# A change to a kernel

A Trainium2 kernel in raw Bass. Each change is traced through the code before it is run; then its result is given, and at the end why.

## The inputs

From the reference program:

~~~python
D_MODEL = 2048
BATCH = 1
SEQ = 256
DEPTH = 2
CHUNK = 64
NORM_EPS = 1e-6
NEG_INF = -1e30
A_HEADS = 16
A_KV_HEADS = 4
A_GROUP = A_HEADS // A_KV_HEADS
A_HEAD_DIM = 64
A_WINDOW = 128
A_WIN_CHUNKS = A_WINDOW // CHUNK
A_BAND = A_WIN_CHUNKS * CHUNK
REL_BUCKETS = 32
REL_MAX_DIST = 128
B_HEADS = 8
B_KEY_DIM = 128
B_VAL_DIM = 128
B_CONV = 4
LRU_WIDTH = D_MODEL
LRU_BLOCKS = 8
LRU_BLOCK_W = LRU_WIDTH // LRU_BLOCKS
LRU_C = 8.0
LRU_CONV = 4
D_FF = 4 * D_MODEL
N_EVEN = (DEPTH + 1) // 2
N_ODD = DEPTH // 2
A_Q = A_HEADS * A_HEAD_DIM
A_KV = A_KV_HEADS * A_HEAD_DIM
B_QK = B_HEADS * B_KEY_DIM
B_V = B_HEADS * B_VAL_DIM
B_CONV_CH = 2 * B_QK + B_V
EVEN_SPLITS = (A_Q, A_KV, A_KV, B_CONV_CH, B_V, B_HEADS, B_HEADS)
EVEN_IN = sum(EVEN_SPLITS)
EVEN_MIX = A_Q + B_V
kernel_name = 'hybrid_swa_gdn_rglru_block'
~~~

The reference program's inputs, by name, type and shape:

~~~text
x: float32 [1, 256, 2048]
norm_g: float32 [2, 4, 2048]
w_in_even: float32 [1, 2048, 5648]
w_out_even: float32 [1, 2048, 2048]
attn_sinks: float32 [1, 16]
rel_bias: float32 [32, 16]
gdn_conv_w: float32 [1, 4, 3072]
gdn_a_log: float32 [1, 8]
gdn_dt_bias: float32 [1, 8]
gdn_norm_g: float32 [1, 128]
w_in_odd: float32 [1, 2048, 4096]
w_out_odd: float32 [1, 2048, 2048]
rec_conv_w: float32 [1, 4, 2048]
rec_conv_b: float32 [1, 2048]
lru_gate_w: float32 [1, 2, 8, 256, 256]
lru_gate_b: float32 [1, 2, 2048]
lru_lambda: float32 [1, 2048]
w_up: float32 [2, 2048, 8192]
w_down: float32 [2, 8192, 2048]
~~~

## The kernel

This version passes the check below. Parts that the changes do not touch are left out, as marked.

~~~python
from contextlib import ExitStack
import concourse.bass as bass
from concourse import mybir
import numpy as np
ALU = mybir.AluOpType
ACT = mybir.ActivationFunctionType
AXX = mybir.AxisListType.X
F32 = mybir.dt.float32
F32R = mybir.dt.float32r
P = 128
T = 256
D = 2048
KT = D // P
EPS = 1e-6
NEG = -1e30
HEADS_A, KV_HEADS, DH = 16, 4, 64
HEADS_B = 8
C = 128
NCH = T // C
# ... lines 20 to 22 left out
PAIR = 2
BW = 512
SLOTS = 4
BT = BW // P
EVEN_QKV, EVEN_GATE, EVEN_ATT = 6, 2, 3
PP_IN = D // (P * PAIR)
# ... lines 29 to 39 left out
COL_GN = COL_CONVB + 4 * 24
COL_RCW = COL_GN + 1
COL_RCB = COL_RCW + 4 * KT
COL_GB = COL_RCB + KT
# ... lines 44 to 68 left out
def trunk(nc, x_d, stream_d, ba_d, cols_d, rows_d, rel_bias_d, const_d, onehot_d, out_d):
    bias_rows_d = nc.dram_tensor("bias_rows", (P, HEADS_A, REL), F32).ap()
    with ExitStack() as ctx:
        def sb(name, shape, dt=F32, where=ctx):
            return where.enter_context(nc.sbuf_tensor(name, shape, dt))
        sems = {}
        def S(name):
            if name not in sems:
                sems[name] = ctx.enter_context(nc.semaphore(name))
            return sems[name]
        ps = ctx.enter_context(nc.psum_tensor("ps", [P, 8, 512], F32))
# ... lines 80 to 83 left out
        xs = sb("xs", [P, KT, 2, T], F32R)
# ... lines 85 to 87 left out
        r_pre = sb("r_pre", [P, T])
# ... lines 89 to 92 left out
        def g_col(layer, which, k):
            c0 = COL_G + (layer * 4 + which) * KT
# ... lines 95 to 100 left out
        ba_w = sb("ba_w", [P, KT, 16], where=even)
        ba_s = sb("ba_s", [P, KT, 2, 16], F32R, where=even)
# ... lines 103 to 121 left out
        with ExitStack() as tmp:
# ... lines 123 to 125 left out
            bias = sb("bias", [P, HEADS_A, T], where=tmp)
# ... lines 127 to 133 left out
        with ExitStack() as tmp:
            xb = sb("xb", [P, KT, T], where=tmp)
            xbs = sb("xbs", [P, KT, 2, T], F32R, where=tmp)
            zpo = sb("zpo", [P, BT, T + 3], where=tmp)
            gt = sb("gt", [P, 2, BT, T], where=tmp)
            th = sb("th", [P, 2, 2, T], where=tmp)
            av = sb("av", [P, 2, 2, T], where=tmp)
            qv = sb("qv", [P, 2, 2, T], where=tmp)
            hv = sb("hv", [P, BT, T], where=tmp)
            ge = sb("ge", [P, BT, T], where=tmp)
            lc = sb("lc", [P, 8, KT], where=tmp)
        with ExitStack() as tmp:
            hid = sb("hid", [P, HT, 2, T], F32R, where=tmp)
            y = sb("y", [P, KT, T], where=tmp)
            ev = sb("ev", [P, BT, T], where=tmp)
        def MT4(c, h):
            return kb[:, :, :].rearrange("p h (c t) -> p (h c) t", c=NCH)[:, HG * c + h]
        UPS = {"up00": 0, "up01": 1, "up10": 2, "up11": 3}
        SECOND = {"down01": 0, "down11": 1}
        block = ctx.enter_context(nc.Block())
        starts, pair0, block0 = {}, 0, 0
        for name, blocks, pairs in (("even_in", 11, PAIRS_EVEN_IN), ("even_out", 4, PAIRS_OUT),
                                    ("up00", UP_BLOCKS, UP_BLOCKS * PP_IN), ("down00", 4, 4 * PP_DOWN),
                                    ("up01", UP_BLOCKS, UP_BLOCKS * PP_IN), ("down01", 4, 4 * PP_DOWN),
                                    ("odd_x", 4, 4 * PP_IN), ("odd_g", 12, 4 * (2 + PP_IN)),
                                    ("odd_out", 4, PAIRS_OUT),
                                    ("up10", UP_BLOCKS, UP_BLOCKS * PP_IN), ("down10", 4, 4 * PP_DOWN),
                                    ("up11", UP_BLOCKS, UP_BLOCKS * PP_IN), ("down11", 4, 4 * PP_DOWN)):
            starts[name] = (pair0, block0)
            pair0 += pairs
            block0 += blocks
        assert pair0 == TOTAL_PAIRS and all(p % SLOTS == 0 for p, _ in starts.values())
        class Chain:
            def __init__(self, eng, sem):
                self.eng, self.sem, self.n = eng, sem, 0
            def link(self, ins):
                ins.then_inc(self.sem, 1)
                self.n = self.n + 1
                self.eng.wait_ge(self.sem, self.n)
        def fori(eng, chain, count, per, body):
            n0 = chain.n
            with eng.Fori(0, count) as i:
                chain.n = n0 + i * per
                body(i)
            made = chain.n - (n0 + i * per) if False else per
            chain.n = n0 + count * made
        def rep(ap, n):
            return ap.unsqueeze(len(ap.shape)).to_broadcast(list(ap.shape) + [n])
        def tokens(ap):
            return ap.unsqueeze(1).to_broadcast([P, BT, T])
        def tiles(buf, i, n=BT):
            return buf[:, n * i:n * i + n] if isinstance(i, int) else buf[:, bass.ds(n * i, n)]
        def one(buf, i):
            return buf[:, i] if isinstance(i, int) else buf[:, bass.ds(i, 1)].rearrange("p o t -> p (o t)")
        def col(i):
            return cols[:, i:i + 1] if isinstance(i, int) else cols[:, bass.ds(i, 1)]
        def chunked(ap):
            return ap.rearrange("p h (c t) -> p c h t", c=NCH)
        STATS = {"even_pre": 0, "even_post": 1, "mlp0_pre": 2, "mlp0_post": 3,
                 "odd_pre": 4, "odd_post": 5, "mlp1_pre": 6, "mlp1_post": 7}
        PRES = {"even": 0, "mlp0": 1, "odd": 2, "mlp1": 3}
        LAYER = {"even": 0, "mlp0": 0, "odd": 1, "mlp1": 1}
        WHICH = {"even": 0, "mlp0": 2, "odd": 0, "mlp1": 2}
        lam = cols[:, COL_LAM:COL_LAM + KT]
        @block.sync
        def _(sp):
# ... lines 200 to 203 left out
            with sp.Fori(1, TOTAL_PAIRS // SLOTS) as q:
                for i in range(SLOTS):
                    sp.wait_ge(S("lo_ready"), SLOTS * (q - 1) + i + 1)
                    sp.dma_start(raw[:, i], stream_d[bass.ds(SLOTS * q + i, 1)].rearrange("o p n -> (o p) n")
                                 ).then_inc(S(f"raw_in{i}"), 16)
            for i in range(4):
                sp.wait_ge(S("x_ready"), 3 * KT + 4 * i + 4)
# ... lines 211 to 213 left out
        def _(pool):
# ... lines 215 to 251 left out
            pool.dma_start(bias[:, :, :], skew).then_inc(S("bias_in"), 16)
# ... lines 253 to 255 left out
        def _(act):
            chain = Chain(act, S("act_chain"))
            ACTIVATE = nc.scalar.activation
            def split(q, i):
                s = i % SLOTS
                act.wait_ge(S(f"raw_in{s}"), 16 * (q + i // SLOTS) + 16)
                act.wait_ge(S("slots_free"), SLOTS * q + i + 1)
                ACTIVATE(wH[:, s], raw[:, s].rearrange("p (k n) -> p k n", k=PAIR), ACT.Copy
                         ).then_inc(S("hi_ready"), 1)
            def splits(q, i, a, b):
                for k in range(a, b):
                    split(q, i + SLOTS + k)
            def copy_low(q, done, B, s):
                act.wait_ge(S("slots_free"), SLOTS * q + done + SLOTS)
                ACTIVATE(lowp[:, s], ps[:, 4 * s:4 * s + 4, T:2 * T], ACT.Copy).then_inc(S("low_copied"), 1)
# ... lines 271 to 286 left out
            def operand(name):
                n = PRES[name]
                for k in range(KT):
# ... lines 290 to 292 left out
                    else:
                        act.wait_ge(S("x_ready"), KT * (n - 1) + k + 1)
# ... lines 295 to 325 left out
            ACTIVATE(ba_s[:, :, 0, :], ba_w[:, :, :], ACT.Copy).then_inc(S("baH_ready"), 1)
# ... lines 327 to 331 left out
            ACTIVATE(tok[:, 2, 0:2], ps[:, 1, 0:2], ACT.Sqrt, scale=1.0 / D, bias=eps_col).then_inc(S("ba_std"), 1)
# ... lines 333 to 337 left out
            ACTIVATE(qkr[:, :, :], ps[:, 2, 0:32].rearrange("p (c n) -> p c n", c=2), ACT.Sqrt, bias=eps_col
# ... lines 339 to 347 left out
            for g in range(2):
# ... lines 349 to 354 left out
                for l in range(LEVELS):
                    for c in range(NCH) if l > 0 else ():
                        act.wait_ge(S("p_ready"), 2 * (LEVELS * g + l) + c + 1)
                        ACTIVATE(dec[:, c], ps[:, c, :].rearrange("p (h t) -> p h t", h=HG), ACT.Copy
                                 ).then_inc(S("px_ready"), 1)
                act.wait_ge(S("vn0_ready"), g + 1)
                ACTIVATE(dec[:, 0], ps[:, 6, :].rearrange("p (h t) -> p h t", h=HG), ACT.Copy).then_inc(S("vn_copied"), 1)
                ACTIVATE(kbe[:, :, :], ps[:, 7, :].rearrange("p (h t) -> p h t", h=HG), ACT.Copy, scale=-1.0
                         ).then_inc(S("wt_copied"), 1)
                act.wait_ge(S("st_ready"), g + 1)
                ACTIVATE(st[:, :, :], ps[:, 0, :].rearrange("p (h t) -> p h t", h=HG), ACT.Copy).then_inc(S("st_copied"), 1)
                act.wait_ge(S("vn1_ready"), g + 1)
                ACTIVATE(dec[:, 1], ps[:, 1, :].rearrange("p (h t) -> p h t", h=HG), ACT.Copy).then_inc(S("vn_copied"), 1)
# ... lines 368 to 371 left out
                ACTIVATE(At[:, :, :, :], ps[:, 4:6, :].rearrange("p c (h t) -> p c h t", h=HG), ACT.Sqrt,
                         scale=1.0 / C, bias=eps_col).then_inc(S("o_std"), 1)
                act.wait_ge(S("o_gated"), g + 1)
                for h in range(HG):
                    ACTIVATE(xs[:, 8 + HG * g + h, 0, :].rearrange("p (c t) -> p c t", c=NCH), XT[:, :, h, :],
                             ACT.Copy, scale=cols[:, COL_GN:COL_GN + 1]).then_inc(S("msH_ready"), 1)
            act.wait_ge(S("brow_mm"), 1)
            ACTIVATE(brow[:, :], ps[0:HEADS_A, 0, 0:REL], ACT.Copy).then_inc(S("brow_ready"), 1)
            act.wait_ge(S("vt_mm"), 1)
            ACTIVATE(vtok[:, :, :], ps[:, 1, :].rearrange("p (c n) -> p c n", c=NCH), ACT.Copy).then_inc(S("vtok_ready"), 1)
            for kv in range(KV_HEADS):
                act.wait_ge(S("max_ready"), kv + 1)
                for hh in range(4):
                    for c in range(NCH):
                        a, n = (0, C) if c == 0 else (C, 2 * C)
                        u = 4 * c + hh
                        ACTIVATE(sc[:, hh, a:a + n], sc[:, hh, a:a + n], ACT.Exp, bias=sm[:, 1, u:u + 1],
                                 accum_out=sm[:, 2, u:u + 1]).then_inc(S("exp_done"), 1)
                ACTIVATE(sm[:, 3, :], sm[:, 4, :], ACT.Exp).then_inc(S("exp_done"), 1)
                act.wait_ge(S("pt_mm"), 4 * kv + 4)
                ACTIVATE(pT[:, :, :], ps[:, 0:4, 0:3 * C], ACT.Copy).then_inc(S("pt_ready"), 1)
                for i in range(2):
                    act.wait_ge(S("att_o"), 2 * kv + i + 1)
                    ACTIVATE(xs[:, 2 * kv + i, 0, :], ps[:, 4 + i, 0:T], ACT.Copy).then_inc(S("aH_ready"), 1)
# ... lines 396 to 405 stand in the diff
                            act.wait_ge(S("y_ready"), 4 * SECOND[phase] + b + 1)
                        else:
                            act.wait_ge(S("sets_free"), starts[phase][1] + b + 3)
                        square(name + "_post", b, y[:, 4 * b:4 * b + 4])
                if squares:
                    std(name + "_post", r_post, 0)
            def up_phase(phase, name):
                q0, B0 = starts[phase][0] // SLOTS, starts[phase][1]
                n0 = UPS[phase] * UP_BLOCKS
                def block_(b, s):
                    splits(q0 + 2 * b, 0, 0, PP_IN)
                    copy_low(q0 + 2 * b, PP_IN, 0, s)
                    if isinstance(b, int) and b == 0 and UPS[phase] % 2 == 0:
                        std(name + "_pre", r_pre, 1 - s)
                    act.wait_ge(S("relu_done"), n0 + b + 1)
                    ACTIVATE(tiles(hid, b)[:, :, 0, :], ev[:, :, :], ACT.Copy).then_inc(S("hidH"), 1)
                s0 = B0 % 2
                block_(0, s0)
                block_(1, 1 - s0)
                def two_(i):
                    for u in range(2):
                        block_(2 * i + 2 + u, (s0 + u) % 2)
                fori(act, chain, UP_BLOCKS // 2 - 1, 0, two_)
            def phase_args(phase):
                return starts[phase][0] // SLOTS, starts[phase][1] % 2
            out_phase("even_out", "even", PP_IN, *phase_args("even_out"))
            def mlp(l, name, ends):
                operand(name)
                up_phase(f"up{l}0", name)
                out_phase(f"down{l}0", name, PP_DOWN, *phase_args(f"down{l}0"), squares=False)
                up_phase(f"up{l}1", name)
                out_phase(f"down{l}1", name, PP_DOWN, *phase_args(f"down{l}1"), ends=ends)
            mlp(0, "mlp0", False)
# ... lines 439 to 487 stand in the diff
            chain = Chain(dve, S("dve_chain"))
            link = chain.link
            V = nc.vector
            nc.vector.memset(eps_col, EPS).then_inc(S("eps_ready"), 1)
            dve.sem_inc(S("slots_free"), SLOTS)
            dve.sem_inc(S("sets_free"), 2)
            nc.vector.memset(zp[:, :, 0:3], 0.0)
            def split(q, i):
                s = i % SLOTS
                dve.wait_ge(S("hi_ready"), SLOTS * q + i + 1)
                V.tensor_tensor(wL[:, s], raw[:, s].rearrange("p (k n) -> p k n", k=PAIR), wH[:, s].bitcast(F32),
                                ALU.subtract).then_inc(S("lo_ready"), 1)
            def splits(q, i, a, b):
                for k in range(a, b):
                    split(q, i + SLOTS + k)
            def add_parts(out, B, s):
                dve.wait_ge(S("low_copied"), B + 1)
                V.tensor_tensor(out, ps[:, 4 * s:4 * s + 4, 0:T], lowp[:, s], ALU.add).then_inc(S("sets_free"), 1)
                dve.wait_ge(S("sets_free"), B + 3)
            def rstd(name, buf):
                dve.wait_ge(S("std_ready"), STATS[name] + 1)
                link(V.reciprocal(buf[:, :], buf[:, :]))
            def operand(name, k):
                dve.wait_ge(S("xH_ready"), KT * PRES[name] + k + 1)
                V.scalar_tensor_tensor(out=xs[:, k, 1, :], in0=x[:, k, :], scalar=g_col(LAYER[name], WHICH[name], k),
                                       in1=xs[:, k, 0, :].bitcast(F32), op0=ALU.mult, op1=ALU.subtract
                                       ).then_inc(S("xL_ready"), 1)
            def post(name, following):
                rstd(name + "_post", r_post)
                for k in range(0, KT + 2, 2):
                    if k < KT:
                        link(V.tensor_tensor(y[:, k:k + 2], y[:, k:k + 2],
                                             r_post[:, :].unsqueeze(1).to_broadcast([P, 2, T]), ALU.mult))
                        for j in range(k, k + 2):
                            V.scalar_tensor_tensor(out=x[:, j, :], in0=y[:, j, :],
                                                   scalar=g_col(LAYER[name], WHICH[name] + 1, j),
                                                   in1=x[:, j, :], op0=ALU.mult, op1=ALU.add
                                                   ).then_inc(S("x_ready"), 1)
# ... lines 526 to 533 stand in the diff
                        if tap == 0 and bias_col is None:
                            last = V.tensor_scalar(out[:, j], src, w, None, ALU.mult)
                        elif tap == 0:
                            last = V.tensor_scalar(out[:, j], src, w, col(bias_col + k0 + j), ALU.mult, ALU.add)
                        else:
                            last = V.scalar_tensor_tensor(out=out[:, j], in0=src, scalar=w, in1=out[:, j],
                                                          op0=ALU.mult, op1=ALU.add)
                    if tap < 3:
                        link(last)
                return last
            def log1p(w_, z, p, e, out):
# ... lines 545 to 549 left out
                for k in (13, 11, 9, 7, 5, 3):
                    link(V.scalar_tensor_tensor(out=p, in0=p, scalar=1.0 / k, in1=z, op0=ALU.add, op1=ALU.mult))
                link(V.scalar_tensor_tensor(out=p, in0=p, scalar=1.0, in1=w_, op0=ALU.add, op1=ALU.mult))
                link(V.tensor_scalar(out, p, 2.0, None, ALU.mult))
            for k in range(KT):
# ... lines 555 to 557 left out
            def even_block(b, q, s):
                splits(q, 0, 0, PP_IN)
                if not isinstance(b, int) or b < EVEN_QKV:
                    add_parts(zp[:, :, 3:3 + T], b, s)
                    if isinstance(b, int) and b == 0:
                        rstd("even_pre", r_pre)
                    link(V.tensor_tensor(zp[:, :, 3:3 + T], zp[:, :, 3:3 + T], tokens(r_pre[:, :]), ALU.mult))
                    if not isinstance(b, int) or b > 0:
                        dve.wait_ge(S("silu_done"), b)
                    convolve(zp, cv, lambda tap: COL_CONVB + tap * 24, 4 * b).then_inc(S("preact_ready"), 1)
                elif b < EVEN_QKV + EVEN_GATE:
                    dve.wait_ge(S("silu_done"), b)
                    add_parts(cv[:, :, :], b, s)
                    V.tensor_tensor(cv[:, :, :], cv[:, :, :], tokens(r_pre[:, :]), ALU.mult
                                    ).then_inc(S("preact_ready"), 1)
                else:
                    part = att[:, 4 * (b - 8):4 * (b - 8) + 4]
                    add_parts(part, b, s)
                    link(V.tensor_tensor(part, part, tokens(r_pre[:, :]), ALU.mult))
# ... lines 577 to 582 left out
            fori(dve, chain, 2, 2 * 4, two)
# ... lines 584 to 586 left out
            dve.sem_inc(S("even_in_done"), 1)
            dve.wait_ge(S("baH_ready"), 1)
            V.tensor_tensor(ba_s[:, :, 1, :], ba_w[:, :, :], ba_s[:, :, 0, :].bitcast(F32), ALU.subtract
# ... lines 590 to 620 left out
            V.tensor_tensor(tok[:, 15, :], ps[:, 3, 16:32], tok[:, 14, :], ALU.subtract).then_inc(S("gam_ready"), 1)
# ... lines 622 to 625 left out
            for g in range(2):
# ... lines 627 to 632 left out
                for c in range(NCH):
                    for h in range(HG):
                        last = V.tensor_scalar(dec[:, c, h], ps[:, 4 + h, 256 + C * c:256 + C * c + C],
                                               tok[:, 14, 8 * c + HG * g + h:8 * c + HG * g + h + 1], 0.0,
                                               ALU.subtract, ALU.min)
                last.then_inc(S("diff_ready"), 1)
# ... lines 639 to 656 left out
                V.tensor_tensor(XT[:, :, :, :].rearrange("p c h t -> p (c h) t"), eye,
                                kb[:, :, :].rearrange("p h (c t) -> p (h c) t", c=NCH), ALU.subtract
                                ).then_inc(S("xt0_ready"), 1)
                for c in range(NCH):
                    dve.wait_ge(S("p_ready"), 2 * LEVELS * g + c + 1)
                    V.tensor_tensor(X[:, c], ident.unsqueeze(1).to_broadcast([P, HG, C]), bank(c), ALU.subtract
                                    ).then_inc(S("inv_ready"), 1)
                for l in range(1, LEVELS):
                    for c in range(NCH):
                        dve.wait_ge(S("u_ready"), 2 * ((LEVELS - 1) * g + l - 1) + c + 1)
                        V.tensor_tensor(X[:, c], X[:, c], bank(2 + c), ALU.subtract)
                        V.tensor_tensor(XT[:, c], XT[:, c], bank(4 + c), ALU.subtract).then_inc(S("inv_ready"), 1)
# ... lines 669 to 674 left out
                for h in range(HG):
                    dve.wait_ge(S("msH_ready"), HG * g + h + 1)
                    k = 8 + HG * g + h
                    last = V.scalar_tensor_tensor(out=xs[:, k, 1, :].rearrange("p (c t) -> p c t", c=NCH),
                                                  in0=XT[:, :, h, :], scalar=cols[:, COL_GN:COL_GN + 1],
                                                  in1=xs[:, k, 0, :].rearrange("p (c t) -> p c t", c=NCH).bitcast(F32),
                                                  op0=ALU.mult, op1=ALU.subtract)
                link(last)
            dve.sem_inc(S("gdn_done"), 1)
            dve.wait_ge(S("bias_in"), 16)
            V.memset(bias[:, :, 0:DH], NEG)
            V.memset(bias[0:DH, :, 3 * DH:4 * DH], NEG)
            link(V.memset(bias[DH:P, :, DH:2 * DH], NEG))
            dve.wait_ge(S("rows_a_in"), 16)
            for kv in range(KV_HEADS):
# ... lines 690 to 693 left out
                V.scalar_tensor_tensor(out=sc[:, :, 0:C], in0=ps[:, 0:4, 0:C], scalar=float(DH) ** -0.5,
                                       in1=bias[:, hs, C:2 * C], op0=ALU.mult, op1=ALU.add)
                link(V.scalar_tensor_tensor(out=sc[:, :, C:3 * C], in0=ps[:, 0:4, C:3 * C], scalar=float(DH) ** -0.5,
                                            in1=bias[:, hs, :], op0=ALU.mult, op1=ALU.add))
# ... lines 698 to 703 left out
                V.tensor_tensor(v2(4), v2(1), sink, ALU.add).then_inc(S("max_ready"), 1)
                dve.wait_ge(S("exp_done"), 9 * kv + 9)
                link(V.tensor_tensor(sm[:, 5, :], sm[:, 2, :], sm[:, 3, :], ALU.add))
                link(V.reciprocal(sm[:, 5, :], sm[:, 5, :]))
                V.tensor_tensor(sc[:, :, 0:C], sc[:, :, 0:C], rep(sm[:, 5, 0:4], C), ALU.mult)
                V.tensor_tensor(sc[:, :, C:3 * C], sc[:, :, C:3 * C], rep(sm[:, 5, 4:8], 2 * C), ALU.mult
                                ).then_inc(S("probs"), 1)
                for i in range(2):
                    dve.wait_ge(S("aH_ready"), 2 * kv + i + 1)
# ... lines 713 to 723 stand in the diff
                        V.tensor_tensor(dst, dst, ev[:, :, :], ALU.add).then_inc(S("y_ready"), 1)
                        dve.wait_ge(S("y_ready"), 4 * SECOND[phase] + b + 1)
            def up_phase(phase, name):
                q0, B0 = starts[phase][0] // SLOTS, starts[phase][1]
                n0 = UPS[phase] * UP_BLOCKS
                def block_(b, s):
                    splits(q0 + 2 * b, 0, 0, PP_IN)
                    add_parts(ev[:, :, :], B0 + b, s)
                    if isinstance(b, int) and b == 0 and UPS[phase] % 2 == 0:
                        rstd(name + "_pre", r_pre)
                    link(V.tensor_tensor(ev[:, :, :], ev[:, :, :], tokens(r_pre[:, :]), ALU.mult))
# ... lines 735 to 737 left out
                    V.tensor_tensor(tiles(hid, b)[:, :, 1, :], ev[:, :, :], tiles(hid, b)[:, :, 0, :].bitcast(F32),
                                    ALU.subtract).then_inc(S("hidL"), 1)
                s0 = B0 % 2
                block_(0, s0)
                block_(1, 1 - s0)
                def two_(i):
                    for u in range(2):
                        block_(2 * i + 2 + u, (s0 + u) % 2)
                fori(dve, chain, UP_BLOCKS // 2 - 1, 2, two_)
            def mlp(l, name, following):
                up_phase(f"up{l}0", name)
                out_phase(f"down{l}0", PP_DOWN)
                up_phase(f"up{l}1", name)
                out_phase(f"down{l}1", PP_DOWN, part=1, ends=following is None)
                post(name, following)
            out_phase("even_out", PP_IN)
            post("even", "mlp0")
            mlp(0, "mlp0", "odd")
            V.memset(zpo[:, :, 0:3], 0.0)
            link(V.tensor_scalar(lc[:, 3, :], lam, -1.0, None, ALU.mult))
            V.tensor_tensor(lc[:, 4, :], lc[:, 3, :], lam, ALU.max).then_inc(S("lam_abs"), 1)
            dve.wait_ge(S("lam_exp"), 1)
            log1p(lc[:, 2, :], lc[:, 6, :], lc[:, 7, :], lc[:, 5, :], lc[:, 4, :])
# ... lines 761 to 813 stand in the diff
        def _(pe):
            MM = nc.tensor.matmul
            chain = Chain(pe, S("pe_chain"))
            def pair(q, i, s, k0, operand, first, last, ready=None):
                slot = i % SLOTS
                pe.wait_ge(S("lo_ready"), SLOTS * q + i + 1)
                for kk in range(PAIR):
                    k = k0 + kk
                    if ready is not None:
                        ready(k)
                    xhl = operand[:, k] if isinstance(k, int) else operand[:, bass.ds(k, 1)].rearrange("p o a t -> p (o a) t")
                    for j in range(BT):
                        MM(ps[:, 4 * s + j, :], wH[:, slot, kk, j * P:(j + 1) * P], xhl,
                           start=first and kk == 0, stop=False)
# ... lines 828 to 834 stand in the diff
                    xhl = xbs[:, bass.ds(k0 + kk, 1)].rearrange("p o a t -> p (o a) t")
                    for j in range(BT):
                        w_ = slice(j * P, (j + 1) * P)
                        MM(ps[:, 4 * s + j, 0:T], wH[:, i % SLOTS, kk, w_], xhl[:, 0, :], start=kk == 0, stop=False)
                        MM(ps[:, 4 * s + j, 0:T], wH[:, i % SLOTS, kk, w_], xhl[:, 1, :], start=False, stop=False)
                        mm = MM(ps[:, 4 * s + j, 0:T], wL[:, i % SLOTS, kk, w_], xhl[:, 0, :], start=False,
                                stop=kk == PAIR - 1)
                mm.then_inc(S("slots_free"), 1)
            def whole_block(q, i0, B, s, pairs, operand, ready=None, stat=None, k0=0):
                pe.wait_ge(S("sets_free"), B + 1)
                for p in range(pairs):
                    if stat is not None and p == pairs - 1:
                        sums(stat, 1 - s)
                    pair(q, i0 + p, s, k0 + PAIR * p, operand, p == 0, p == pairs - 1, ready)
# ... lines 849 to 854 left out
            def behind_norm(phase, name, blocks, body_rest):
                pass
            xs_ready = lambda name: (lambda k: pe.wait_ge(S("xL_ready"), KT * PRES[name] + k + 1))
            pe.wait_ge(S("con_in"), 16)
            whole_block(0, 0, 0, 0, PP_IN, xs, xs_ready("even"), "even_pre")
            pe.wait_ge(S("std_ready"), 1)
            def two(i):
                whole_block(4 * i + 2, 0, 2 * i + 1, 1, PP_IN, xs)
                whole_block(4 * i + 4, 0, 2 * i + 2, 0, PP_IN, xs)
            fori(pe, chain, 5, 0, two)
            pe.wait_ge(S("baL_ready"), 1)
            pe.wait_ge(S("even_in_done"), 1)
            for c in range(NCH):
                for k in range(KT):
                    MM(ps[:, 0, 32 * c:32 * c + 32], xs[:, k, 0, C * c:C * c + C], ba_s[:, k], start=k == 0, stop=False)
                    MM(ps[:, 0, 32 * c:32 * c + 16], xs[:, k, 1, C * c:C * c + C], ba_s[:, k, 0], start=False,
                       stop=k == KT - 1)
# ... lines 872 to 971 left out
            for kv in range(KV_HEADS):
                if kv > 0:
                    pe.wait_ge(S("pt_ready"), kv)
                for hh in range(4):
                    p0 = DH * (hh % 2)
                    src = att[:, 8 + kv // 2] if kv % 2 == hh % 2 else ksw[:, kv // 2]
                    q_ = att[p0:p0 + DH, 2 * kv + hh // 2]
                    MM(ps[:, hh, 0:C], q_[:, 0:C], src[p0:p0 + DH, 0:C], start=True, stop=True)
                    MM(ps[:, hh, C:3 * C], q_[:, C:2 * C], src[p0:p0 + DH, 0:T], start=True, stop=True
# ... lines 981 to 989 left out
                for hh in range(4):
                    p0 = DH * (hh % 2)
                    o_ = ps[p0:p0 + DH, 4 + hh // 2]
# ... lines 993 to 998 left out
            def out_phase(phase, pairs, operand, ready, stat=None):
                q0, B0 = starts[phase][0] // SLOTS, starts[phase][1]
                s0 = B0 % 2
                def two_(i):
                    for u in range(2):
                        b = 2 * i + u
                        whole_block(q0 + b * (pairs // SLOTS), 0, B0 + b, (s0 + u) % 2, pairs, operand, ready)
                fori(pe, chain, 2, 0, two_)
                if stat is not None:
                    sums(stat, 0)
            def behind(phase, name, blocks):
                q0, B0 = starts[phase][0] // SLOTS, starts[phase][1]
                s0 = B0 % 2
                whole_block(q0, 0, B0, s0, PP_IN, xs, xs_ready(name), name + "_pre")
                pe.wait_ge(S("std_ready"), STATS[name + "_pre"] + 1)
                whole_block(q0 + 2, 0, B0 + 1, 1 - s0, PP_IN, xs)
                def two_(i):
                    for u in range(2):
                        b = 2 * i + 2 + u
                        whole_block(q0 + 2 * b, 0, B0 + b, (s0 + u) % 2, PP_IN, xs)
                fori(pe, chain, blocks // 2 - 1, 0, two_)
            def up_rest(phase):
                q0, B0 = starts[phase][0] // SLOTS, starts[phase][1]
                s0 = B0 % 2
                def two_(i):
                    for u in range(2):
                        b = 2 * i + u
                        whole_block(q0 + 2 * b, 0, B0 + b, (s0 + u) % 2, PP_IN, xs)
                fori(pe, chain, UP_BLOCKS // 2, 0, two_)
            def hid_ready(phase):
                return lambda k: pe.wait_ge(S("hidL"), UPS[phase] * UP_BLOCKS + k // BT + 1) if k % BT == 0 else None
            def mlp(l, name):
                behind(f"up{l}0", name, UP_BLOCKS)
                out_phase(f"down{l}0", PP_DOWN, hid, hid_ready(f"up{l}0"))
                up_rest(f"up{l}1")
                out_phase(f"down{l}1", PP_DOWN, hid, hid_ready(f"up{l}1"), name + "_post")
            pe.wait_ge(S("msH_ready"), 8)
            pe.wait_ge(S("aL_ready"), 8)
            out_phase("even_out", PP_IN, xs, None, "even_post")
# ... lines 1038 to 1055 stand in the diff
    from concourse.bass_utils import run_bass_kernel_spmd as _run
    a = {k: np.asarray(v) for k, v in inputs.items()}
    def by_tile(w):
        return w.reshape(-1, P).T
    def stream(w):
# ... lines 1061 to 1067 left out
    gates = [np.concatenate([gw[0, n], gw[1, n]], axis=1) for n in range(8)]
# ... lines 1069 to 1076 left out
    for i in range(4):
        parts += [stream(gates[2 * i]), stream(gates[2 * i + 1]), stream(wo[:, i * BW:(i + 1) * BW])]
    parts.append(stream(a["w_out_odd"][0]))
    mlp(1)
    arrays = {
        "x_t": a["x"][0].reshape(T, KT, P).transpose(2, 1, 0),
        "w_stream": np.concatenate(parts),
        "w_ba": we[:, 5632:].reshape(KT, P, 16).transpose(1, 0, 2),
# ... lines 1085 to 1096 left out
    args.append(nc.dram_tensor("out_t", (P, KT, T), F32, kind="ExternalOutput").ap())
# ... lines 1098 to 1100 left out
~~~

## The check

Each version is built for the chip and then run in the instruction-level simulator with its race detector on. The run must end, and the outputs must be finite and agree with the reference within bounds. A version can fail by a data race, a semaphore race, a deadlock, NaN or inf, wrong values, a read of memory that it has not written, or a refusal by the build. The simulator fills memory that was never written with NaN and refuses most reads of bytes that still belong to an earlier tile.

## Change 1, to the kernel above

~~~diff
--- before.py
+++ after.py
@@ -396,10 +396,13 @@
             def to_y(name, b, q, pairs, s, last):
                 splits(q, 0, 0, pairs if not last else pairs - SLOTS)
                 copy_low(q, pairs, 0, s)
-            def out_phase(phase, name, pairs, q0, s0, squares=True, ends=False):
+            def out_phase(phase, name, pairs, q0, s0, squares=True, ends=False, extra={}):
                 for b in range(4):
                     q = q0 + b * pairs // SLOTS
-                    splits(q, 0, 0, pairs - SLOTS if ends and b == 3 else pairs)
+                    for p in range(pairs - SLOTS if ends and b == 3 else pairs):
+                        splits(q, 0, p, p + 1)
+                        if b == 0 and p in extra:
+                            extra[p]()
                     copy_low(q, pairs, 0, (s0 + b) % 2)
                     if squares:
                         if phase in SECOND:
@@ -439,49 +442,64 @@
             operand("odd")
             act.wait_ge(S("lam_abs"), 1)
             ACTIVATE(lc[:, 5, :], lc[:, 4, :], ACT.Exp, scale=-1.0).then_inc(S("lam_exp"), 1)
-            q0, B0 = starts["odd_x"][0] // SLOTS, starts["odd_x"][1]
+            p0, B0 = starts["odd_x"]
+            def xb_high(b):
+                act.wait_ge(S("xb_ready"), b + 1)
+                ACTIVATE(xbs[:, 4 * b:4 * b + 4, 0, :], xb[:, 4 * b:4 * b + 4], ACT.Copy).then_inc(S("xbH"), 1)
             for b in range(4):
                 s = (B0 + b) % 2
-                splits(q0 + 2 * b, 0, 0, PP_IN)
-                copy_low(q0 + 2 * b, PP_IN, 0, s)
+                for p in range(PP_IN):
+                    splits(0, p0 + PP_IN * b + p, 0, 1)
+                    if b > 0 and p == 5:
+                        xb_high(b - 1)
+                copy_low(0, p0 + PP_IN * (b + 1), 0, s)
                 if b == 0:
                     std("odd_pre", r_pre, 1 - s)
-                act.wait_ge(S("xb_ready"), b + 1)
-                ACTIVATE(xbs[:, 4 * b:4 * b + 4, 0, :], xb[:, 4 * b:4 * b + 4], ACT.Copy).then_inc(S("xbH"), 1)
-            q0, B0 = starts["odd_g"][0] // SLOTS, starts["odd_g"][1]
-            def gates(it, q, i0, sA, n):
-                for u, s in ((0, sA), (1, 1 - sA)):
-                    splits(q, i0 + u, 0, 1)
-                    act.wait_ge(S("slots_free"), SLOTS * q + i0 + u + 1 + SLOTS)
-                    for j in range(4):
-                        c_ = col(COL_GB + KT * (j // 2) + 4 * it + 2 * u + j % 2)
-                        sig = ACTIVATE(gt[:, u, j], ps[:, 4 * s + j, 0:T], ACT.Sigmoid, bias=c_)
-                        if j >= 2:
-                            sig.then_inc(S("low_copied" if j == 2 else "sets_free"), 1)
-                i1 = i0 + 2
-                splits(q, i1, 0, 3)
+            p0, B0 = starts["odd_g"]
+            def sigmoids(it, u):
+                s = (B0 + 3 * it + u) % 2
+                act.wait_ge(S("slots_free"), p0 + 10 * it + u + 1 + SLOTS)
+                for j in range(4):
+                    sig = ACTIVATE(gt[:, u, j], ps[:, 4 * s + j, 0:T], ACT.Sigmoid,
+                                   bias=col(COL_GB + KT * (j // 2) + 4 * it + 2 * u + j % 2))
+                    if j >= 2:
+                        sig.then_inc(S("low_copied" if j == 2 else "sets_free"), 1)
+            def decays(it):
                 act.wait_ge(S("sets_free"), B0 + 3 * it + 4)
                 for u in range(2):
                     for j in range(2):
-                        c_ = lc[:, 2, bass.ds(4 * it + 2 * u + j, 1)]
+                        c_ = lc[:, 2, 4 * it + 2 * u + j:4 * it + 2 * u + j + 1]
                         ACTIVATE(th[:, u, j], gt[:, u, j], ACT.Tanh, scale=c_)
                         ACTIVATE(av[:, u, j], gt[:, u, j], ACT.Exp, scale=c_).then_inc(S("a_ready"), 1)
                 act.wait_ge(S("a_ready"), 4 * it + 4)
                 ACTIVATE(qv[:, :, :, :], av[:, :, :, :], ACT.Square).then_inc(S("a_squared"), 1)
-                splits(q, i1, 3, 5)
+            def root(it):
                 act.wait_ge(S("q_ready"), it + 1)
                 ACTIVATE(qv[:, :, :, :], qv[:, :, :, :], ACT.Sqrt, scale=-1.0).then_inc(S("q_sqrt"), 1)
-                splits(q, i1, 5, 8)
-                copy_low(q, i1 + PP_IN, 0, sA)
+            def gelu(it):
                 act.wait_ge(S("ge_ready"), it + 1)
                 ACTIVATE(ge[:, :, :], ge[:, :, :], ACT.Gelu_apprx_tanh).then_inc(S("gelu_done"), 1)
+            def hg_high(it):
                 act.wait_ge(S("hg_ready"), it + 1)
-                ACTIVATE(tiles(xbs, it)[:, :, 0, :], hv[:, :, :], ACT.Copy).then_inc(S("hgH"), 1)
-            def two_gates(i):
-                gates(2 * i, q0 + 5 * i, 0, B0 % 2, 0)
-                gates(2 * i + 1, q0 + 5 * i, 10, (B0 + 1) % 2, 0)
-            fori(act, chain, 2, 0, two_gates)
-            out_phase("odd_out", "odd", PP_IN, *phase_args("odd_out"))
+                ACTIVATE(xbs[:, 4 * it:4 * it + 4, 0, :], hv[:, :, :], ACT.Copy).then_inc(S("hgH"), 1)
+            for it in range(4):
+                for p in range(10):
+                    splits(0, p0 + 10 * it + p, 0, 1)
+                    if p == 0 and it > 0:
+                        gelu(it - 1)
+                    if p < 2:
+                        sigmoids(it, p)
+                    elif p == 2:
+                        if it > 0:
+                            hg_high(it - 1)
+                        decays(it)
+                    elif p == 5:
+                        root(it)
+                        if it == 0:
+                            xb_high(3)
+                copy_low(0, p0 + 10 * (it + 1), 0, (B0 + 3 * it + 2) % 2)
+            odd_tail = {0: lambda: gelu(3), 2: lambda: hg_high(3)}
+            out_phase("odd_out", "odd", PP_IN, *phase_args("odd_out"), extra=odd_tail)
             mlp(1, "mlp1", True)
         @block.vector
         def _(dve):
@@ -526,8 +544,8 @@
                     if k > 0 and following is not None:
                         operand(following, k - 2)
                         operand(following, k - 1)
-            def convolve(buf, out, tap_col, k0, bias_col=None):
-                for tap in range(4):
+            def convolve(buf, out, tap_col, k0, bias_col=None, taps=range(4)):
+                for tap in taps:
                     for j in range(BT):
                         w = col(tap_col(tap) + k0 + j)
                         src = buf[:, j, tap:tap + T]
@@ -713,11 +731,14 @@
                     V.tensor_tensor(xs[:, 2 * kv + i, 1, :], ps[:, 4 + i, 0:T], xs[:, 2 * kv + i, 0, :].bitcast(F32),
                                     ALU.subtract).then_inc(S("aL_ready"), 1)
             dve.wait_ge(S("aL_ready"), 8)
-            def out_phase(phase, pairs, part=0, ends=False):
+            def out_phase(phase, pairs, part=0, ends=False, extra={}):
                 q0, B0 = starts[phase][0] // SLOTS, starts[phase][1]
                 for b in range(4):
                     s = (B0 + b) % 2
-                    splits(q0 + b * pairs // SLOTS, 0, 0, pairs - SLOTS if ends and b == 3 else pairs)
+                    for p in range(pairs - SLOTS if ends and b == 3 else pairs):
+                        if b == 0 and p in extra:
+                            extra[p]()
+                        splits(q0 + b * pairs // SLOTS, 0, p, p + 1)
                     dst = y[:, 4 * b:4 * b + 4]
                     add_parts(dst if part == 0 else ev[:, :, :], B0 + b, s)
                     if part == 1:
@@ -761,53 +782,67 @@
             link(V.scalar_tensor_tensor(out=lc[:, 4, :], in0=lc[:, 3, :], scalar=0.0, in1=lc[:, 4, :],
                                         op0=ALU.max, op1=ALU.add))
             link(V.tensor_scalar(lc[:, 2, :], lc[:, 4, :], -LRU_C, None, ALU.mult))
-            q0, B0 = starts["odd_x"][0] // SLOTS, starts["odd_x"][1]
+            px0, Bx0 = starts["odd_x"]
+            def odd_conv(b, step):
+                dst = xb[:, 4 * b:4 * b + 4]
+                if step == 0:
+                    add_parts(zpo[:, :, 3:3 + T], Bx0 + b, (Bx0 + b) % 2)
+                    if b == 0:
+                        rstd("odd_pre", r_pre)
+                    link(V.tensor_tensor(zpo[:, :, 3:3 + T], zpo[:, :, 3:3 + T], tokens(r_pre[:, :]), ALU.mult))
+                if step < 4:
+                    last = convolve(zpo, dst, lambda tap: COL_RCW + tap * KT, 4 * b, COL_RCB, taps=[step])
+                    if step == 3:
+                        last.then_inc(S("xb_ready"), 1)
+                else:
+                    dve.wait_ge(S("xbH"), b + 1)
+                    V.tensor_tensor(xbs[:, 4 * b:4 * b + 4, 1, :], dst, xbs[:, 4 * b:4 * b + 4, 0, :].bitcast(F32),
+                                    ALU.subtract).then_inc(S("xbL"), 1)
+            CONV_AT = {0: 0, 1: 1, 2: 2, 3: 3, 6: 4}
             for b in range(4):
-                s = (B0 + b) % 2
-                splits(q0 + 2 * b, 0, 0, PP_IN)
-                add_parts(zpo[:, :, 3:3 + T], B0 + b, s)
-                if b == 0:
-                    rstd("odd_pre", r_pre)
-                link(V.tensor_tensor(zpo[:, :, 3:3 + T], zpo[:, :, 3:3 + T], tokens(r_pre[:, :]), ALU.mult))
-                dst = xb[:, 4 * b:4 * b + 4]
-                convolve(zpo, dst, lambda tap: COL_RCW + tap * KT, 4 * b, COL_RCB).then_inc(S("xb_ready"), 1)
-                dve.wait_ge(S("xbH"), b + 1)
-                V.tensor_tensor(xbs[:, 4 * b:4 * b + 4, 1, :], dst, xbs[:, 4 * b:4 * b + 4, 0, :].bitcast(F32),
-                                ALU.subtract).then_inc(S("xbL"), 1)
-            qg0, Bg0 = starts["odd_g"][0] // SLOTS, starts["odd_g"][1]
-            def gates(it, q, i0, sA):
-                B = Bg0 + 3 * it
-                splits(q, i0, 0, 2)
-                i1 = i0 + 2
-                splits(q, i1, 0, 1)
-                dve.wait_ge(S("sets_free"), B + 4)
-                xt = tiles(xb, it).rearrange("p (u j) t -> p u j t", u=2)
-                link(V.tensor_tensor(xt, xt, gt[:, :, 2:4, :], ALU.mult))
-                dve.wait_ge(S("a_squared"), it + 1)
-                V.scalar_tensor_tensor(out=qv[:, :, :, :], in0=qv[:, :, :, :], scalar=1.0, in1=th[:, :, :, :],
-                                       op0=ALU.add, op1=ALU.mult).then_inc(S("q_ready"), 1)
-                splits(q, i1, 1, 5)
-                dve.wait_ge(S("q_sqrt"), it + 1)
-                link(V.tensor_tensor(xt, xt, qv[:, :, :, :], ALU.mult))
-                for j in range(4):
-                    last = V.tensor_tensor_scan(hv[:, j], av[:, j // 2, j % 2],
-                                                one(xb, 4 * it + j), 0.0, ALU.mult, ALU.add)
-                    if j == 1:
-                        splits(q, i1, 5, 6)
-                link(last)
-                splits(q, i1, 6, 8)
-                add_parts(ge[:, :, :], B + 2, sA)
+                for p in range(PP_IN):
+                    if b > 0 and p in CONV_AT:
+                        odd_conv(b - 1, CONV_AT[p])
+                    splits(0, px0 + PP_IN * b + p, 0, 1)
+            pg0, Bg0 = starts["odd_g"]
+            def gate_branch(it):
+                add_parts(ge[:, :, :], Bg0 + 3 * it + 2, (Bg0 + 3 * it + 2) % 2)
                 V.tensor_tensor(ge[:, :, :], ge[:, :, :], tokens(r_pre[:, :]), ALU.mult).then_inc(S("ge_ready"), 1)
+            def gated(it):
                 dve.wait_ge(S("gelu_done"), it + 1)
                 V.tensor_tensor(hv[:, :, :], hv[:, :, :], ge[:, :, :], ALU.mult).then_inc(S("hg_ready"), 1)
+            def hg_low(it):
                 dve.wait_ge(S("hgH"), it + 1)
-                V.tensor_tensor(tiles(xbs, it)[:, :, 1, :], hv[:, :, :], tiles(xbs, it)[:, :, 0, :].bitcast(F32),
-                                ALU.subtract).then_inc(S("hgL"), 1)
-            def two_gates(i):
-                gates(2 * i, qg0 + 5 * i, 0, Bg0 % 2)
-                gates(2 * i + 1, qg0 + 5 * i, 10, (Bg0 + 1) % 2)
-            fori(dve, chain, 2, 2 * 3, two_gates)
-            out_phase("odd_out", PP_IN)
+                V.tensor_tensor(xbs[:, 4 * it:4 * it + 4, 1, :], hv[:, :, :],
+                                xbs[:, 4 * it:4 * it + 4, 0, :].bitcast(F32), ALU.subtract).then_inc(S("hgL"), 1)
+            for it in range(4):
+                xt = xb[:, 4 * it:4 * it + 4].rearrange("p (u j) t -> p u j t", u=2)
+                for p in range(10):
+                    if it > 0 and p == 0:
+                        gate_branch(it - 1)
+                    elif it > 0 and p == 1:
+                        gated(it - 1)
+                    elif it > 0 and p == 3:
+                        hg_low(it - 1)
+                    if it == 0 and p in CONV_AT:
+                        odd_conv(3, CONV_AT[p])
+                    splits(0, pg0 + 10 * it + p, 0, 1)
+                    if p == 2:
+                        dve.wait_ge(S("sets_free"), Bg0 + 3 * it + 4)
+                        link(V.tensor_tensor(xt, xt, gt[:, :, 2:4, :], ALU.mult))
+                    elif p == 4:
+                        dve.wait_ge(S("a_squared"), it + 1)
+                        V.scalar_tensor_tensor(out=qv[:, :, :, :], in0=qv[:, :, :, :], scalar=1.0, in1=th[:, :, :, :],
+                                               op0=ALU.add, op1=ALU.mult).then_inc(S("q_ready"), 1)
+                    elif p == 6:
+                        dve.wait_ge(S("q_sqrt"), it + 1)
+                        link(V.tensor_tensor(xt, xt, qv[:, :, :, :], ALU.mult))
+                        for j in range(4):
+                            last = V.tensor_tensor_scan(hv[:, j], av[:, j // 2, j % 2], xb[:, 4 * it + j], 0.0,
+                                                        ALU.mult, ALU.add)
+                        link(last)
+            odd_tail = {0: lambda: gate_branch(3), 1: lambda: gated(3), 3: lambda: hg_low(3)}
+            out_phase("odd_out", PP_IN, extra=odd_tail)
             post("odd", "mlp1")
             mlp(1, "mlp1", None)
         @block.tensor
@@ -828,7 +863,8 @@
                         mm = MM(ps[:, 4 * s + j, 0:T], wL[:, slot, kk, j * P:(j + 1) * P], xhl[:, 0, :],
                                 start=False, stop=last and kk == PAIR - 1)
                 mm.then_inc(S("slots_free"), 1)
-            def gate_block(q, i, B, s, k0):
+            def gate_block(it, q, i, B, s, k0):
+                pe.wait_ge(S("xbL"), it + 1)
                 pe.wait_ge(S("sets_free"), B + 1)
                 pe.wait_ge(S("lo_ready"), SLOTS * q + i + 1)
                 for kk in range(PAIR):
@@ -1038,18 +1074,17 @@
             mlp(0, "mlp0")
             behind("odd_x", "odd", 4)
             qg0, Bg0 = starts["odd_g"][0] // SLOTS, starts["odd_g"][1]
-            pe.wait_ge(S("xbL"), 4)
             def gates(it, q, i0, sA):
                 B = Bg0 + 3 * it
-                gate_block(q, i0, B, sA, 4 * it)
-                gate_block(q, i0 + 1, B + 1, 1 - sA, 4 * it + 2)
+                gate_block(it, q, i0, B, sA, 4 * it)
+                gate_block(it, q, i0 + 1, B + 1, 1 - sA, 4 * it + 2)
                 whole_block(q, i0 + 2, B + 2, sA, PP_IN, xs)
             def two_gates(i):
                 gates(2 * i, qg0 + 5 * i, 0, Bg0 % 2)
                 gates(2 * i + 1, qg0 + 5 * i, 10, (Bg0 + 1) % 2)
             fori(pe, chain, 2, 0, two_gates)
-            pe.wait_ge(S("hgL"), 4)
-            out_phase("odd_out", PP_IN, xbs, None, "odd_post")
+            out_phase("odd_out", PP_IN, xbs, lambda k: pe.wait_ge(S("hgL"), k // 4 + 1) if k % 4 == 0 else None,
+                      "odd_post")
             mlp(1, "mlp1")
 def kernel(**inputs):
     import concourse.bacc as _bacc
~~~

### Trace

1. Hunks in order.
- ACT `out_phase`: splits go one pair at a time; in block 0 an `extra[p]` runs after split p.
- ACT odd phases: `xb_high(b-1)` moves to p 5 of the next block. Gates are unrolled into `sigmoids`, `decays`, `root`, `gelu` and `hg_high`. They touch `slots_free`, `low_copied`, `sets_free`, `a_ready`, `ge_ready`, `hg_ready`, gt/th/av/qv/ge/hv/xbs and the PSUM sets.
- DVE `convolve`: gains `taps`.
- DVE `out_phase`: extras run before the split.
- DVE odd phases: `odd_conv(b-1, step)` runs inside the next block. `gate_branch`, `gated` and `hg_low` run inside the next iteration or in odd_out.
- PE `gate_block`: waits `xbL >= it + 1`; the blanket `xbL >= 4` is gone.
- PE odd_out: `hgL` is awaited per four k.

2. Pair numbering. `splits(0, p0 + p, 0, 1)` calls `split(0, p0+p+4)`, so q=0 with absolute i gives slot i%4, `raw_in` threshold 16*(i//4)+16 and `hi_ready` i+1. These equal the old thresholds, because every start is a multiple of 4. Per iteration there are 10 pairs: two gates and eight for the branch. Four iterations make 40, which agrees with 4*(2+PP_IN) and PP_IN=8.

3. Does the delayed convolution keep zpo and xb safe? Steps 0..2 link after each tap. Step 3 ends with `xb_ready`, and step 4 waits `xbH >= b+1`, which ACT raises only after xb_ready. The next step 0, which overwrites zpo, comes later on DVE. That wait covers the last tap's reads of zpo as well.

4. Could `xb_high(3)` deadlock? DVE at it 0: p 0 step 0, p 1 step 1, p 2 step 2 and then `sets_free >= Bg0+4`, p 3 step 3. ACT supplies the two sigmoid sets at p 0 and 1. ACT p 5 does split 5, root(0), which needs q_ready from DVE p 4, then xb_high(3). DVE step 4 at p 6 needs xbH 4. DVE's split at p 5 uses a high half issued before root. PE iteration 1 needs xbL 2, and iteration 3 needs xbL 4, both supplied by then. No cycle appears.

5. Buffer reuse across iterations. At it 1, ACT p 0 runs split, `gelu(0)` (waits ge_ready 1), then `sigmoids(1,0)`, which overwrites gt. DVE raises ge_ready after its linked read of gt and its linked scans, so gt, av, th and qv are free. hv is rewritten at p 6, after `hg_low(0)` at p 3. That op's read of hv is followed by further DVE work, including a link before the scans. ge is rewritten by gate_branch(1) at it 2, after gated(0) with its hg_ready, hgH round trip. For xbs, hg_high(0) follows hg_ready 1, which lies behind the gate matmuls of iteration 0 through sigmoids, so PE's reads of tiles 0..3 are over.

6. Now `sets_free`, which has two incrementing engines: DVE in `add_parts` and ACT on the j==3 sigmoid. It starts at 2; after all blocks through B are drained it holds B+3. PE's block B waits `sets_free >= B + 1`, meaning that blocks through B-2 are drained. The scheme counts only, so it needs drains to come in block order. Are they still in order?

7. At it 1 and later: block Bg0+3it-1 is drained by DVE in `gate_branch(it-1)`, whose following multiply raises ge_ready. ACT waits ge_ready in `gelu(it-1)` before `sigmoids(it,0)`, so the ACT increment follows the DVE one. Inside an iteration DVE waits `Bg0+3*it+4` before draining the third block. Those places are ordered.

8. At it 0 the condition `if p == 0 and it > 0` skips gelu. The preceding block is Bg0-1, odd_x block 3, drained by DVE in `odd_conv(3, 0)` at DVE's it 0, p 0. What precedes the ACT increment of `sigmoids(0,0)`?
- `copy_low` of odd_x block 3 waits only for PE to finish that block.
- ACT split of pair pg0+4 waits `slots_free >= pg0+5` and raw data, whose DMA waits `lo_ready >= pg0+1`. DVE made that low half at odd_x b 3, p 4, because splits run four pairs ahead. That is before odd_conv(3,0).
- PE's `gate_block(0, ...)` on pair pg0 waits `xbL >= 1` (odd_conv(0,4), long done), `sets_free >= Bg0+1` (drains through Bg0-2 suffice) and `lo_ready >= pg0+1`.
- `xb_high(2)` at ACT b 3, p 5 waits only xb_ready 3.
Nothing on that list contains DVE's drain of Bg0-1. Previously ACT waited `xb_ready >= 4` before gates and PE waited `xbL >= 4`; both orderings are removed there.

9. Consequence with numbers. After Bg0-2 is drained sets_free is Bg0+1. Two unordered increments follow: DVE's for Bg0-1 and ACT's for Bg0. DVE's own wait after add_parts is `B+3 = Bg0+2`. PE's second gate block, Bg0+1, waits `sets_free >= Bg0+2`. Either increment can meet either wait. If ACT's arrives first, PE starts writing banks of set (Bg0+1)%2, the very set DVE reads in add_parts for Bg0-1, and DVE may pass its wait before zpo is complete. So a data race also follows, by way of the ambiguous count. PE completion order gives nothing here, since DVE and ACT are independent queues.

10. `low_copied` is raised by ACT alone, in queue order, so its counts stay meaningful. DVE's threshold Bg0 for block Bg0-1 is met by that block's copy.

11. Tail: ACT odd_out b 0 runs split 0, gelu(3), splits 1 and 2, hg_high(3). DVE runs gate_branch(3), split 0, gated(3), split 1, split 2, hg_low(3), split 3. PE's first odd_out k waits hgL 1, and k 12 waits hgL 4. Pairs 4 to 7 need low halves made at DVE p 0..3, all reachable. In odd_out all drains are DVE's, so no second mixing occurs.

12. Weighing: deadlock, shapes and buffer reuse come out clean. The one fault is at the odd_x to odd_g boundary, where ACT's and DVE's increments of `sets_free` are unordered and the waits for Bg0+2 can be met by either. The structure is independent of timing, so a race detector should report it even if the values happen to come right. The semaphore ambiguity is met ahead of the PSUM conflict that it permits. Forecast: a semaphore race on `sets_free`, with a data race as the next most likely label.

Verdict before the run: it fails with a semaphore race (chance of passing: 7 in 100).

### Result

The version failed with a semaphore race.

~~~text
SemaphoreRace: DVE (I-5215) waits for semaphore $179 sets_free >= 45, which can be met by DVE (I-5213) (incremented it to 45) and also by Activation (I-1984) (incremented it to 46): on hardware the wait may pass after either.
~~~

## Trying a fix

Steps 8 and 9 found this. `sets_free >= 45` is DVE's `B + 3` for block 42, `Bg0 - 1`. ACT's increment, which the message puts at 46, belongs to the first sigmoids. ACT must wait for that drain, `B0 + 2`, before `sigmoids(0, 0)`; later iterations have `gelu`.

~~~diff
--- before.py
+++ after.py
@@ -488,4 +488,6 @@
                     if p == 0 and it > 0:
                         gelu(it - 1)
+                    elif p == 0:
+                        act.wait_ge(S("sets_free"), B0 + 2)
                     if p < 2:
                         sigmoids(it, p)
~~~

With `B0` 43, ACT waits for 45, which only DVE's drain can complete, since ACT's next increment follows its own wait. That orders ACT's increment after the one which DVE and PE count. DVE reaches `odd_conv(3, 0)` with the low copy already issued and needs no later ACT work, so no cycle arises. The remaining risk is a data race or another ambiguous count in the reordered odd phases that the early stop hid; the recounted handshakes look sound. Chance of passing: 85 in 100.

The patched version passed the check.

The pass confirms that ordering ACT's first odd_g increment behind DVE's drain of odd_x block 3 closes the fault; the patched version was not run on a chip. It cures the fault with one wait. DVE may reach `odd_conv(3, 0)` before the low copy is issued; no cycle arises because `copy_low` stands ahead of the new wait in ACT's queue. What it gives up is the chance for `sigmoids(0, 0)` to run before that drain; the delayed convolution and later interleaving stay. The same threshold on PE's first `gate_block` would also order them, but would hold those matmuls back too.

## Why change 1 failed

The deciding rule is that an increment which a wait for at least a count does not count, but which can also meet it in place of one that it counts, must be ordered after that wait or after the increments that it counts; ACT's first odd_g increment was ordered after neither. Before the change ACT's `xb_ready` wait and PE's blanket `pe.wait_ge(S("xbL"), 4)` both came after the last odd_x drain. A chip could be harmed: an early ACT increment would let PE's second gate block write the set DVE still reads, a bank overlap the Trainium skill's PSUM page calls `PSUM_COLLISION`. Not run.

The trace in hindsight. Steps 8 and 9 decided it, and both hold: the first found the missing order, the second the waits that it spoils. The PSUM conflict of step 9 is likely real in the failing version but was not reported. The patched version excludes it, since the count at which PE's second gate block starts now includes DVE's drain. Its pass, with the rest of the schedule kept, supports the deadlock and buffer-reuse findings of steps 4, 5 and 11 in the simulator only.

To carry over. When a wait is moved or delayed in a kernel where two engines raise one counting semaphore, check wherever the increments pass from one engine to the other, the first iteration of a phase included, that the later engine's increment is still ordered after the increments that each earlier wait counts, or after that wait itself.
